# A change to a kernel

A Trainium2 kernel in Tile. Each change is traced through the code before it is run; then its result is given, and at the end why.

## The inputs

From the reference program:

~~~python
D_MODEL = 1024
BATCH = 1
SEQ = 2048
DEPTH = 1
SSM_WIDTH = D_MODEL // 2
SSM_GROUP = 16
SSM_GROUPS = SSM_WIDTH // SSM_GROUP
SSM_STATE = 64
DT_MIN = 1e-3
DT_MAX = 1e-1
LAMBDA_RE_MAX = -1e-4
HGRN_WIDTH = D_MODEL // 2
HGRN_HEAD_DIM = 128
HGRN_HEADS = HGRN_WIDTH // HGRN_HEAD_DIM
HGRN_CHUNK = 64
NORM_EPS = 1e-6
IN_WIDTH = 2 * SSM_WIDTH + 5 * HGRN_WIDTH + 2 * D_MODEL
SPLIT_POINTS = (
    SSM_WIDTH,
    2 * SSM_WIDTH,
    2 * SSM_WIDTH + HGRN_WIDTH,
    2 * SSM_WIDTH + 2 * HGRN_WIDTH,
    2 * SSM_WIDTH + 3 * HGRN_WIDTH,
    2 * SSM_WIDTH + 4 * HGRN_WIDTH,
    2 * SSM_WIDTH + 5 * HGRN_WIDTH,
    2 * SSM_WIDTH + 5 * HGRN_WIDTH + D_MODEL,
)
kernel_name = 'hybrid_s5_hgrn2_gated_block'
~~~

The reference program's inputs, by name, type and shape:

~~~text
x: float32 [1, 2048, 1024]
norm_w: float32 [1, 1024]
w_in: float32 [1, 1024, 5632]
ssm_lambda_re: float32 [1, 32, 64]
ssm_lambda_im: float32 [1, 32, 64]
ssm_b_re: float32 [1, 32, 64, 16]
ssm_b_im: float32 [1, 32, 64, 16]
ssm_c_re: float32 [1, 32, 16, 64]
ssm_c_im: float32 [1, 32, 16, 64]
ssm_d: float32 [1, 32, 16]
ssm_log_dt: float32 [1, 32]
ssm_w_glu: float32 [1, 512, 512]
ssm_b_glu: float32 [1, 512]
hgrn_lb_logits: float32 [2, 512]
hgrn_norm_w: float32 [1, 512]
w_proj_a: float32 [1, 512, 1024]
w_proj_b: float32 [1, 512, 1024]
w_out: float32 [1, 1024, 1024]
final_norm_w: float32 [1024]
~~~

## The kernel

This version passes the check below. Parts that the changes do not touch are left out, as marked.

~~~python
import math
from contextlib import ExitStack
import numpy as np
import concourse.bass as bass
import concourse.tile as tile
from concourse import mybir
from concourse._compat import with_exitstack
from concourse.masks import make_identity
F32 = mybir.dt.float32
F32R = mybir.dt.float32r
I32 = mybir.dt.int32
U8 = mybir.dt.uint8
AF = mybir.ActivationFunctionType
ALU = mybir.AluOpType
PSUM = bass.MemoryType.PSUM
# ... lines 16 to 18 left out
HALF = 1024
NBLK = 2
G = 32
EPS = 1e-6
SL_U, SL_QF, SL_VO, SL_ZB, SL_ZA, SL_GA, SL_GB = 0, 2, 6, 10, 12, 14, 18
# ... lines 24 to 48 left out
):
    nc = tc.nc
    V = nc.vector
# ... lines 52 to 55 left out
    rp = ctx.enter_context(tc.tile_pool(name="rp", bufs=56))
    wpool = ctx.enter_context(tc.tile_pool(name="wpool", bufs=3))
    yp = ctx.enter_context(tc.tile_pool(name="yp", bufs=2))
    sp = ctx.enter_context(tc.tile_pool(name="sp", bufs=5))
    hp = ctx.enter_context(tc.tile_pool(name="hp", bufs=2))
    psd = ctx.enter_context(tc.tile_pool(name="psd", bufs=4, space=PSUM))
    psc = ctx.enter_context(tc.tile_pool(name="psc", bufs=2, space=PSUM))
    psm = ctx.enter_context(tc.tile_pool(name="psm", bufs=1, space=PSUM))
    pss = ctx.enter_context(tc.tile_pool(name="pss", bufs=1, space=PSUM))
    dram = ctx.enter_context(tc.tile_pool(name="dram", bufs=1, space=DRAM))
    w_d = dram.tile([128, G, 128], F32, name="w_d")
    v_d = dram.tile([128, G, 128], F32, name="v_d")
    m_d = dram.tile([128, G, 128], F32, name="m_d")
    el_d = dram.tile([128, G, 32], F32, name="el_d")
    eh_d = dram.tile([128, G, 16], F32, name="eh_d")
    u_d = [[dram.tile([8, 16, 8, 128], F32, name=f"u_d{a}_{i}") for i in range(4)] for a in range(2)]
    y_d = [[dram.tile([8, 16, 8, 128], F32, name=f"y_d{a}_{i}") for i in range(4)] for a in range(2)]
    cs_d = [dram.tile([128, 2, 512], F32, name=f"cs_d{b}") for b in range(8)]
    xo_d = [[dram.tile([128, 1024], F32, name=f"xo_d{p}_{k}") for k in range(2)] for p in range(7)]
    ft_d = {}
    for nm, n in (("sg", 16), ("za", 4), ("zb", 4), ("ya", 4), ("yb", 4), ("mb", 8)):
        for a in range(2):
            for j in range(n):
                ft_d[nm, a, j] = dram.tile([128, HALF], F32, name=f"{nm}_d{a}_{j}")
# ... lines 80 to 84 left out
    def e2(name):
        return sp.tile([128, 192], F32, name=name, tag="e", bufs=2)
    def y4(name):
        return yp.tile([128, 1024], F32, name=name, tag="y")
    def wr4(name):
        return wpool.tile([128, 1024], F32, name=name, tag="wr")
    def wo4(name):
        return wpool.tile([128, 1024], F32R, name=name, tag="wo", bufs=5)
    def wo4f(name):
        return wpool.tile([128, 1024], F32, name=name, tag="wo", bufs=5)
    def h2(name, tag):
        return hp.tile([128, 512], F32, name=name, tag=tag)
    def r2(name, dt=F32R):
        return rp.tile([128, 512], dt, name=name, tag="r")
    def split(raw, hi, lo):
        S.activation(hi, raw, AF.Copy)
        V.tensor_tensor(lo, raw, hi.bitcast(F32), op=ALU.subtract)
# ... lines 102 to 116 left out
    carry_d = [dram.tile([128, 128], F32, name=f"carry_d{h}") for h in range(4)]
# ... lines 118 to 126 left out
    def newton_rsqrt(ssq, n, inv_n, y):
# ... lines 128 to 132 left out
        V.tensor_scalar(v, ssq, inv_n, EPS, op0=ALU.mult, op1=ALU.add)
        V.tensor_scalar(i, v.bitcast(I32), 1, None, op0=ALU.logical_shift_right)
        V.tensor_scalar(y.bitcast(I32), i, -1.0, float(0x5F3759DF), op0=ALU.mult, op1=ALU.add)
        for _ in range(3):
# ... lines 137 to 150 left out
        V.scalar_tensor_tensor(e, p, 1.0, ti.bitcast(F32), op0=ALU.add, op1=ALU.mult)
        V.scalar_tensor_tensor(e, x, -87.0, e, op0=ALU.is_ge, op1=ALU.mult)
    def norm_stats(a, b):
        t0 = a * HALF + b * 512
        c0 = a * 8 + b * 4
        for i in range(4):
            rows = slice(t0 + i * 128, t0 + (i + 1) * 128)
# ... lines 158 to 162 left out
            else:
                xr = y4(f"xr{a}{b}{i}")
# ... lines 165 to 184 left out
    PX = [[None] * NBLK for _ in range(8)]
# ... lines 186 to 191 left out
    def plain_apply(b, k, xr):
        pair = []
        for i in range(2):
            n = f"x{'hl'[i]}{b}{k}"
            if b == 0:
                pair.append(r2(n))
            else:
                tg, own = plain_slots[i * 8 + k]
                pair.append((hp, sp, rp)[own].tile([128, 512], F32R, name=n, tag=tg))
# ... lines 201 to 203 left out
        V.scalar_tensor_tensor(xl, xr, w, xh.bitcast(F32), op0=ALU.mult, op1=ALU.subtract)
        PX[k][b] = (xh, xl)
    X = [[[None] * 4 for _ in range(7)] for _ in range(2)]
    def xprep(a, k, rbs):
        t0 = a * HALF
        xa = y4(f"xa{a}{k}")
        xb = y4(f"xb{a}{k}")
        nc.sync.dma_start(xa, xt[k, :, t0 : t0 + HALF])
        nc.sync.dma_start(xb, xt[k + 4, :, t0 : t0 + HALF])
# ... lines 213 to 215 left out
        def op(p, raw):
            n = f"X{a}{k}{p}"
            if a == 0:
                hi, lo = r2(n + "h"), r2(n + "l")
                split(raw, hi, lo)
                X[a][p][k] = (hi, lo)
            else:
                nc.sync.dma_start(xo_d[p][k // 2][:, (k % 2) * 512 : (k % 2) * 512 + 512], raw)
# ... lines 224 to 233 left out
        V.tensor_tensor(t3, b22, b12, op=ALU.subtract)
        V.tensor_tensor(b12, b12, b11, op=ALU.subtract)
        yield
        V.tensor_tensor(b11, b12, b22, op=ALU.subtract)
# ... lines 238 to 243 left out
        V.tensor_tensor(b21, b21, b11, op=ALU.add)
# ... lines 245 to 248 left out
    def x_load(p, kk):
        raw = y4(f"xq{p}{kk}")
        nc.sync.dma_start(raw, xo_d[p][kk])
        yield
        for i in range(2):
            k = kk * 2 + i
            pair = r2(f"X1{k}{p}h"), r2(f"X1{k}{p}l")
            split(raw[:, i * 512 : i * 512 + 512], *pair)
            X[1][p][k] = pair
            yield
    def load_w(src, shape, name, parts=1):
        raw = wr4("r" + name).rearrange("p (k n) -> p k n", k=shape[1])
# ... lines 261 to 263 left out
        for i in range(0, shape[1], st):
            nc.sync.dma_start(raw[:, i : i + st], src[:, i : i + st])
            split(raw[:, i : i + st], hi[:, i : i + st], lo[:, i : i + st])
        return hi, lo
    def stage_w(src, shape, name):
        raw = wr4("r" + name).rearrange("p (k n) -> p k n", k=shape[1])
        nc.sync.dma_start(raw, src)
        return raw, name, [[], []], [0]
    def split_w(st, n):
        raw, name, res, at = st
        k = raw.shape[1]
# ... lines 275 to 277 left out
        split(raw[:, i : i + n], res[0][:, i : i + n], res[1][:, i : i + n])
        at[0] = i + n
        return res
    rb0 = [None, None]
    def plain_w(sl, wide):
        res = []
        for kh in range(2):
            n = f"w0_{sl}_{kh}"
            raw = wr4("r" + n).rearrange("p (k n) -> p k n", k=4)
# ... lines 287 to 290 left out
            for i in range(2):
                nc.sync.dma_start(raw[:, i * 2 : i * 2 + 2], wi[sl, kh, :, i * 2 : i * 2 + 2])
# ... lines 293 to 296 left out
                split(raw[:, i * 2 : i * 2 + 2], hi, lo)
                res += [(hi[:, k], lo[:, k]) for k in range(2)]
        return res
    def plain(sl, b, w, evac, defer=None, pool=None):
        pool, tg = pool or (psd, "psd")
        ps = {}
        for kh in range(2):
            for ft in range(2):
                tick()
                if kh == 0:
                    ps[ft] = pool.tile([128, 512], F32, name=f"pd_{sl}_{ft}{b}", tag=tg)
                o = ps[ft]
                fs = slice(ft * 128, ft * 128 + 128)
                for k in range(kh * 4, kh * 4 + 4):
# ... lines 311 to 315 left out
                if kh == 1:
# ... lines 317 to 321 left out
                    else:
                        defer.append(done)
                yield
    def w_ops(a, sl):
        n = f"{a}_{sl}"
        if sl in wc_d:
            for p in range(7):
                t = wo4(f"w{n}_{p}")
                nc.sync.dma_start(t.bitcast(F32), wc_d[sl][p])
                yield t
            return
# ... lines 333 to 339 stand in the diff
            t = wo4(f"w{n}_{p}")
            v = t.rearrange("p (i k n) -> p i k n", i=2, k=4)
            split(raw, v[:, 0], v[:, 1])
            if a == 0:
                nc.sync.dma_start(wc_d[sl][p], t.bitcast(F32))
# ... lines 345 to 351 left out
        V.tensor_tensor(s1, a21, a22, op=ALU.add)
        yield t
        V.tensor_tensor(s2_, a11, s1, op=ALU.subtract)
        yield op(2, s2_)
        t = op(3, s1)
        V.tensor_tensor(a11, a11, a21, op=ALU.subtract)
        yield t
        t = op(4, a11)
        V.tensor_tensor(a12, a12, s2_, op=ALU.add)
# ... lines 361 to 364 left out
    def later(f, steps=2):
        post.append([steps, f])
# ... lines 367 to 372 left out
    def strassen(a, slices, ahead=3):
        n = len(slices)
        order = []
        for i in range(n):
            order.append((i, 0))
# ... lines 378 to 381 left out
        gens = [w_ops(a, sl) for sl, _ in slices]
        ops = {}
        st = [dict() for _ in range(n)]
        def fetch(t):
            if t < len(order) and order[t] not in ops:
# ... lines 387 to 393 stand in the diff
            sl, evac = slices[i]
            nm = f"{a}_{sl}"
            z = st[i]
            if p in (0, 1, 3):
                z[p] = psd.tile([128, 512], F32, name=f"pd{nm}_{p}", tag="psd")
# ... lines 399 to 426 left out
    def u_evac(a, i):
        def evac(ft, b, ps, sb):
# ... lines 429 to 434 left out
            nc.scalar.dma_start(u_d[a][f].rearrange("s p g c -> (p g) s c")[:, :, b * 64 : b * 64 + 64], ut)
        return evac
    def cmul_small(dst_re, dst_im, ar, ai, br, bi, t0, t1, eng):
        eng.tensor_tensor(t0, ar, br, op=ALU.mult)
        eng.tensor_tensor(t1, ai, bi, op=ALU.mult)
        eng.tensor_tensor(dst_re, t0, t1, op=ALU.subtract)
        eng.tensor_tensor(t0, ar, bi, op=ALU.mult)
        eng.tensor_tensor(t1, ai, br, op=ALU.mult)
        eng.tensor_tensor(dst_im, t0, t1, op=ALU.add)
    def small_params():
        for i in range(2):
            mf = y4(f"mf{i}")[:, 0:704]
# ... lines 447 to 457 left out
        V.tensor_tensor(df, lb_t, mx.unsqueeze(1).to_broadcast([128, 2, 4]), op=ALU.subtract)
# ... lines 459 to 469 left out
    def ssm_build():
        at = wr4("A1tw")
# ... lines 472 to 483 left out
        V.tensor_tensor(x, lr, dt, op=ALU.mult)
# ... lines 485 to 489 left out
        for _ in range(8):
            V.scalar_tensor_tensor(em, em, 2.0, em, op0=ALU.add, op1=ALU.mult)
        V.scalar_tensor_tensor(e8, em, 2.0, em, op0=ALU.add, op1=ALU.mult)
        for _ in range(2):
            V.scalar_tensor_tensor(e8, e8, 2.0, e8, op0=ALU.add, op1=ALU.mult)
        V.tensor_scalar(r8, e8, 1.0, None, op0=ALU.add)
        yield
        y12, y34 = y4("ang12"), y4("ang34")
        y1, y2, y3, y4_ = y12[:, 0:512], y12[:, 512:1024], y34[:, 0:512], y34[:, 512:1024]
        ang, kk, rr, qq = y1[:, 0:256], y1[:, 256:512], y2[:, 0:256], y2[:, 256:512]
        sn_, cs, tt, cm = y3[:, 0:256], y3[:, 256:512], y4_[:, 0:256], y4_[:, 256:512]
# ... lines 501 to 514 left out
        V.tensor_scalar(rr, rr, 0.25, None, op0=ALU.mult)
        V.tensor_tensor(qq, rr, rr, op=ALU.mult)
# ... lines 517 to 519 left out
        V.scalar_tensor_tensor(sn_, sn_, 1.0, rr, op0=ALU.add, op1=ALU.mult)
# ... lines 521 to 524 left out
        V.tensor_scalar(cs, cs, 1.0, None, op0=ALU.add)
        for _ in range(2):
            yield
            V.scalar_tensor_tensor(tt, sn_, 2.0, cs, op0=ALU.mult, op1=ALU.mult)
            V.scalar_tensor_tensor(cm, sn_, -2.0, sn_, op0=ALU.mult, op1=ALU.mult)
            V.tensor_scalar(cs, cm, 1.0, None, op0=ALU.add)
            V.tensor_copy(sn_, tt)
# ... lines 532 to 534 left out
        s0, k0 = sn3[:, 0, :], cs3[:, 0, :]
        yield
        V.tensor_scalar(q1, em, 1.0, None, op0=ALU.add)
        V.tensor_tensor(ar1, q1, k0, op=ALU.mult)
        V.tensor_tensor(ai1, q1, s0, op=ALU.mult)
        V.tensor_tensor(nr, em, k0, op=ALU.mult)
        V.tensor_tensor(nr, nr, cm0, op=ALU.add)
        V.tensor_tensor(q2, lr, lr, op=ALU.mult)
        V.tensor_tensor(q3, li, li, op=ALU.mult)
        V.tensor_tensor(den, q2, q3, op=ALU.add)
        V.reciprocal(den, den)
        yield
        V.tensor_tensor(q2, nr, lr, op=ALU.mult)
        V.tensor_tensor(q3, ai1, li, op=ALU.mult)
        V.tensor_tensor(q2, q2, q3, op=ALU.add)
        V.tensor_tensor(cfr, q2, den, op=ALU.mult)
        V.tensor_tensor(q2, ai1, lr, op=ALU.mult)
        V.tensor_tensor(q3, nr, li, op=ALU.mult)
        V.tensor_tensor(q2, q2, q3, op=ALU.subtract)
        V.tensor_tensor(cfi, q2, den, op=ALU.mult)
# ... lines 555 to 577 left out
        ELt = wr4("EL").rearrange("p (i g j) -> p i g j", i=2, g=G)
        ELr, ELi = ELt[:, 0], ELt[:, 1]
        EH = wr4("EH")[:, 0:512].rearrange("p (i g j) -> p i g j", i=2, g=G)
# ... lines 581 to 615 left out
        V.tensor_tensor(BB, X1, crb, op=ALU.mult)
        V.tensor_tensor(t3, X2, cib, op=ALU.mult)
        V.tensor_tensor(BB, BB, t3, op=ALU.add)
        yield
        V.tensor_tensor(BS, X2, crb, op=ALU.mult)
        V.tensor_tensor(t3, X1, cib, op=ALU.mult)
        V.tensor_tensor(BS, BS, t3, op=ALU.subtract)
# ... lines 623 to 629 left out
        zt = e2("zt")
        P.memset(zt, 0.0)
        for s in range(1, 8):
            for g0 in range(0, G, 8):
                nc.sync.dma_start(
                    m_d[s * 16 : s * 16 + 16, g0 : g0 + 8, 0 : 16 * s],
                    zt[0:16, 0:128].unsqueeze(1).to_broadcast([16, 8, 128])[:, :, 0 : 16 * s],
                )
        for q in range(4):
            gs = slice(q * 8, q * 8 + 8)
            four = lambda t: t.rearrange("p (g s q) -> p g s q", g=8, s=8)
            C = four(wr4(f"C{q}"))
            Tm = four(y4(f"Tm{q}"))
            W = four(wr4(f"W{q}"))
            sh4 = [128, 8, 8, 16]
            pw = lambda A, lo: A[:, gs, lo : lo + 8].unsqueeze(3).to_broadcast(sh4)
            bv = lambda B: B[:, gs, :].unsqueeze(2).to_broadcast(sh4)
# ... lines 647 to 649 left out
            nc.sync.dma_start(v_d[:, gs, :], C.rearrange("p g t q -> p g (t q)"))
# ... lines 651 to 655 left out
            WT = wr4(f"WT{q}").rearrange("p (g n) -> p g n", g=8)
# ... lines 657 to 673 left out
            nc.sync.dma_start(w_d[:, gs, :], WT)
            dd = sp.tile([16, 8, 16], F32, name=f"dd{q}", tag="e", bufs=2)
            sh = [16, 8, 16]
            V.tensor_tensor(dd, ident[0:16, 0:16].unsqueeze(1).to_broadcast(sh),
                            d_t[:, gs].unsqueeze(2).to_broadcast(sh), op=ALU.mult)
            V.tensor_tensor(KT[:, :, 0:16], KT[:, :, 0:16], dd, op=ALU.add)
            for s in range(8):
                nc.sync.dma_start(m_d[s * 16 : s * 16 + 16, gs, 16 * s : 128], KT[:, :, 0 : 128 - 16 * s])
    def ssm_batch(a, b, wu_pool, vm_pool, py_pool=(pss, "pss")):
        gs = slice(b * 4, b * 4 + 4)
        g0 = (b % 2) * 4
# ... lines 685 to 723 stand in the diff
        for j in range(4):
            mm(ps[:, j, :], Wt[:, j, :], U[:, j, :], start=True, stop=True)
        t1, t2 = flat(T), flat(t4("T_"))
# ... lines 727 to 732 stand in the diff
        if a == 1:
            p0 = small[:, 160 + (b % 2) * 16 : 164 + (b % 2) * 16]
            p1 = small[:, 168 + (b % 2) * 16 : 172 + (b % 2) * 16]
            V.tensor_tensor(p0, hv, C2[:, :, 1], op=ALU.mult)
            V.tensor_tensor(p1[0:64], hv[64:128], S2[64:128, :, 1], op=ALU.mult)
            V.tensor_tensor(p1[64:128], hv[0:64], S2[0:64, :, 1], op=ALU.mult)
# ... lines 739 to 746 left out
        V.tensor_tensor(t1, t2, C2, op=ALU.mult)
        t3 = flat(t4("t3"))
# ... lines 749 to 760 left out
        py = py_pool[0].tile([128, 4, 128], F32, name=f"psy{a}{b}", tag=py_pool[1])
        for j in range(4):
            mm(py[:, j, :], Mt[:, j, :], U[:, j, :], start=True, stop=False)
            mm(py[:, j, :], Vt[:, j, :], Hs[:, j, :], start=False, stop=True)
        S.activation(t1, py, AF.Copy)
        nc.scalar.dma_start(y_d[a][b // 2].rearrange("t p g c -> (t p) g c")[:, g0 : g0 + 4, :], t1)
# ... lines 767 to 784 stand in the diff
        def evac(ft, b, ps, sb):
            f = i * 2 + ft
            s = ps if sb is None else sb
            e = sn(f"e{nm}{a}{f}{b}")
            S.activation(e, s, AF.Sigmoid)
            if nm == "zb":
# ... lines 791 to 820 left out
    def vo_evac(a, h):
        Vt, Og = [None] * 2, [None] * 2
        HT.setdefault((a, h), [None] * 4)[2:] = [Vt, Og]
        def evac(ft, b, ps, sb):
            if sb is None:
                sb = sn(f"vo{a}{h}{ft}{b}")
                S.activation(sb, ps, AF.Copy)
            def turn():
                pool, tg = (psm, "psm") if a else (pss, "pss")
# ... lines 830 to 832 left out
                if ft == 0:
                    Vt[b] = h2(f"V{a}{h}{b}", "V")
                    S.activation(Vt[b], o, AF.Copy)
# ... lines 836 to 846 left out
        return bass.AP(a.tensor, a.offset + off, [list(a.ap[0])] + [list(d) for d in dims])
    def hgrn_block(a, h, b):
        o8 = (h % 2) * 8
        n = f"{a}{h}{b}"
        F, Q = (t[b] for t in HT[a, h][:2])
# ... lines 852 to 860 stand in the diff
        kl = hp.tile([128, 512], F32R, name="kl" + n, tag="t")
        split(KX, kh, kl)
        tot = F
        off = 0
        m = 0
        for lv in range(9):
            if lv == 1:
                r1, h1, k1 = KX[:, 256:512], kh[:, 0:256], kl[:, 0:256]
# ... lines 869 to 874 stand in the diff
                V.copy_predicated(view(Sb, 1, (255, 2), (2, 128)),
# ... lines 876 to 881 stand in the diff
                mm(pf, ones_r, kl, start=False, stop=True)
                sh = [128, 4, 128]
                V.copy_predicated(Sb, masks[:, 0:128].unsqueeze(1).to_broadcast(sh), ps)
            elif lv <= 5:
                ps = psc.tile([128, 2, 2, 64], F32, name=f"sc{n}_{lv}", tag="psc")
                kx = KX[:, (lv % 2) * 256 : (lv % 2) * 256 + 256]
                for w in range(2):
# ... lines 889 to 894 stand in the diff
                V.copy_predicated(
                    view(Sb, m, (256 - m, 2), (2 * m, 128 // m), (1, m)),
                    masks[:, lv * 256 - 128 : lv * 256 + 128].rearrange("p (a j m) -> p a j m", a=2, m=m),
# ... lines 898 to 903 stand in the diff
                        rs, ts = (r, r + m) if hf == 0 else (r + m, r)
                        for c in (hf * 2, hf * 2 + 1):
                            mm(ps[rs : rs + m, c, ts : ts + m], K[:, c * 128 + rs : c * 128 + rs + m],
                               Q[:, c * 128 + ts : c * 128 + ts + m], start=True, stop=True)
                for hf in range(2):
                    for r in range(0, 128, 2 * m):
                        rs, ts = (r, r + m) if hf == 0 else (r + m, r)
# ... lines 911 to 916 stand in the diff
                KT = h2("KT" + n, "x")
                S.activation(KT, ps, AF.Copy)
            if lv == 0:
                V.tensor_tensor(Q, Q, F, op=ALU.mult)
                m = 1
            elif lv <= 7:
# ... lines 923 to 932 left out
                if lv == 1:
                    tb = h2("t" + n, "t")
                nt = tb[:, off : off + nb]
                off += nb
                V.tensor_tensor(nt, tv[:, :, 0], tv[:, :, 1], op=ALU.mult)
                tot = nt
# ... lines 939 to 944 stand in the diff
        st = h2("st" + n, "st")
        pv = None if (a == 0 and b == 0) else (cin if b == 0 else st_prev[0])
        prevs = [None] * 4
        for c in (0, 1, 3, 2):
            prevs[c] = pv
            if pv is None:
                V.tensor_copy(ch(st, c), ch(ps, c))
            else:
                V.scalar_tensor_tensor(ch(st, c), pv, tot[:, c : c + 1], ch(ps, c), op0=ALU.mult, op1=ALU.add)
            pv = ch(st, c)
        st_prev[0] = pv
# ... lines 956 to 961 stand in the diff
            if prevs[c] is not None:
                mm(ch(ps, c), ch(Q, c), prevs[c], start=False, stop=True)
        oo = O
        V.tensor_tensor(oo, ps, O, op=ALU.mult)
        OO[a, h, b] = oo
        for c in range(4):
            i = o8 + b * 4 + c
            S.activation(ch(KT, c), ch(oo, c), AF.Square, accum_out=ssq[:, i : i + 1])
        yield
    def hgrn_core(a, h):
        o8 = (h % 2) * 8
# ... lines 973 to 978 stand in the diff
    def hgrn_fin(a, h, direct=None):
        o8 = (h % 2) * 8
        y = []
        for b in range(NBLK):
            y.append(sn(f"zy{a}{h}{b}"))
            nc.sync.dma_start(y[b], ft_d["zb", a, h][:, b * 512 : b * 512 + 512])
        yield
        for b in range(NBLK):
# ... lines 987 to 991 left out
            ps = psm.tile([128, 512], F32, name=f"py{a}{h}{b}", tag="psm")
# ... lines 993 to 1022 left out
        tiles = [(jj, f, b) for jj in range(4) for b in range(2) for f in range(2)]
# ... lines 1024 to 1061 left out
    def glu_w():
        for i in range(2):
            raw = wr4(f"rg{i}").rearrange("p (k n) -> p k n", k=4)
            nc.sync.dma_start(raw, wg[i])
            for ft in range(2):
                hi = r2(f"gwh{i}{ft}").rearrange("p (k n) -> p k n", k=4)
                lo = r2(f"gwl{i}{ft}").rearrange("p (k n) -> p k n", k=4)
                split(raw[:, :, ft * 128 : ft * 128 + 128], hi, lo)
# ... lines 1070 to 1072 left out
    def glu_prep(a, b):
        bs = slice(b * 512, b * 512 + 512)
        G_, zs = gp[a, b] = [], []
        for k in range(4):
            if k % 2 == 0:
                pair = y4(f"gy{a}{b}{k}")
            r = pair[:, (k % 2) * 512 : (k % 2) * 512 + 512]
            nc.sync.dma_start(r, ft_d["ya", a, k][:, bs])
            z = h2(f"gz{a}{b}{k}", ("K", "x", "st", "t")[k])
            nc.sync.dma_start(z, ft_d["za", a, k][:, bs])
            gh, gl = r2(f"gh{a}{b}{k}"), r2(f"gl{a}{b}{k}")
            split(r, gh, gl)
            V.tensor_tensor(z, z, r, op=ALU.mult)
            G_.append((gh, gl))
            zs.append(z)
            yield
    def glu(a, b, G_, zs):
        for j in range(4):
            ps = psd.tile([128, 512], F32, name=f"pg{a}{b}{j}", tag="psd")
            mac12(ps, glw[j], slice(0, 128), G_)
            t = sn(f"gs{a}{b}{j}")
# ... lines 1094 to 1100 left out
    def merge(a):
        M = Mt_[a] = [[None] * 8 for _ in range(NBLK)]
# ... lines 1103 to 1107 left out
        for jj in range(4):
            wn = [None, None]
            for fb in range(4):
# ... lines 1111 to 1115 left out
                for br in range(2):
                    sg = sn(f"sgl{a}{b}{j}{br}")
                    res.append(sg)
# ... lines 1119 to 1141 left out
    ow = {}
    def out_w(a, nh, kps, pool):
        for kp in kps:
            if pool is None:
                hi, lo = load_w(wo[nh, kp], [128, 2, 512], f"o{a}{nh}{kp}")
                ow[a, nh, kp] = [(hi[:, k], lo[:, k]) for k in range(2)]
                yield
# ... lines 1149 to 1154 stand in the diff
                lo = pool.tile([128, 512], F32R, name=f"lo{a}{nh}{kp}{k}", tag="r")
                split(raw[:, k], hi, lo)
                res.append((hi, lo))
                yield
    def out_proj(a):
        M = Mt_[a]
# ... lines 1161 to 1164 left out
        for nh in range(2):
            fw.append(wpool.tile([128, 512], F32, name=f"fw{a}{nh}", tag="wt", bufs=2))
            nc.sync.dma_start(fw[nh], fnw[0:1, nh * 512 : nh * 512 + 512].partition_broadcast(128))
        def x_load(nh, tt):
            t0 = a * HALF + tt * 128
            hs[nh, tt] = r2(f"hh{a}{nh}{tt}", F32) if nh == 0 else sn(f"hh{a}{nh}{tt}")
            nc.sync.dma_start(hs[nh, tt], xn[t0 : t0 + 128, nh * 512 : nh * 512 + 512])
        def products(nh, kp, tt, o, w):
            ts_ = slice((tt % 4) * 128, (tt % 4) * 128 + 128)
            for k in range(2):
                kk = kp * 2 + k
                mh, ml = M[tt // 4][kk]
                hi, lo = w[k]
                mm(o, mh[:, ts_], hi, start=(kk == 0), stop=False)
                mm(o, mh[:, ts_], lo, start=False, stop=False)
                mm(o, ml[:, ts_], hi, start=False, stop=(kk == 7))
        def add_x(nh, tt, o):
            hh = hs[nh, tt]
            V.tensor_tensor(hh, hh, o, op=ALU.add)
            i = nh * 8 + tt
            S.activation(o, hh, AF.Square, accum_out=fss[:, i : i + 1])
            if nh == 0:
                V.tensor_tensor(hh, hh, fw[0], op=ALU.mult)
        def finish(first, last):
            t2 = slice(first, last + 1)
            if first == last:
# ... lines 1191 to 1195 left out
                for _ in range(3):
# ... lines 1197 to 1201 left out
            for t in range(first, last + 1):
                t0 = a * HALF + t * 128
                for n2 in range(2):
# ... lines 1205 to 1209 left out
                    nc.sync.dma_start(out[t0 : t0 + 128, n2 * 512 : n2 * 512 + 512], h_)
        def wide(nh, batches):
            ps = [None] * 8
            for kp in range(4):
                if kp == 0:
                    for tt in range(8):
                        x_load(nh, tt)
                w = ow[a, nh, kp]
                for tt in range(8):
                    if tt == 1 and kp < 3:
                        run(out_w(a, nh, (kp + 1,), None))
                    if kp == 0:
                        pool, tg = ((psd, "psd"), (psd, "psd"), (psd, "psd"), (psd, "psd"),
                                    (psc, "psc"), (psc, "psc"), (psm, "psm"), (pss, "pss"))[tt]
                        ps[tt] = pool.tile([128, 512], F32, name=f"pf{a}{nh}{tt}", tag=tg)
                    products(nh, kp, tt, ps[tt], w)
                    if kp == 3:
                        add_x(nh, tt, ps[tt])
                        if tt in batches:
# ... lines 1229 to 1242 stand in the diff
                if nh == 1:
# ... lines 1244 to 1253 stand in the diff
                pass
    def step(g, n=1):
        for _ in range(n):
            next(g, None)
    def timed(dense, n, events):
        ev = sorted(events, key=lambda e: e[0])
        i = 0
        for t in range(n):
# ... lines 1262 to 1264 left out
            next(dense, None)
        for _, f in ev[i:]:
            f()
    def heads(a, first, every=35, last=22):
        ev = []
        cores = [hgrn_core(a, h) for h in range(4)]
        fins = [hgrn_fin(a, h, None if a or h < 3 else (lambda b, y: yb_pair(a, 3, b, y))) for h in range(4)]
        for h in range(4):
            t0 = first + every * h
# ... lines 1274 to 1280 stand in the diff
        return ev
    def steps(ev, g, at):
        for t in at:
            ev.append((t, lambda: step(g)))
        ev.append((at[-1], lambda: run(g)))
    def chain(*gens):
        for g in gens:
            yield from g
    vo = lambda a, h: (SL_VO + h, vo_evac(a, h))
# ... lines 1290 to 1296 stand in the diff
        plain_apply(0, 0, x0)
        for k in range(1, 8):
            plain_apply(0, k, plain_load(0, k))
        w_u1 = plain_w(SL_U + 1, False)
        u0, u1 = u_evac(0, 0), u_evac(0, 1)
        wait = []
        run(plain(SL_U, 0, w_u0, u0, wait))
        norm_stats(0, 0)
        g = plain(SL_U + 1, 0, w_u1, u1, wait)
        step(g)
        for k in range(8):
            plain_apply(1, k, plain_load(1, k))
        step(g, 2)
        rb0[0] = norm_bcast(0, 0, norm_diag(0, 0))
        run(g)
# ... lines 1312 to 1316 left out
        step(g, 3)
        run(g)
        w_qf = plain_w(SL_QF, True)
        g = plain(SL_U + 1, 1, w_u1, u1, wait)
        step(g, 3)
        rb0[1] = norm_bcast(0, 1, norm_diag(0, 1))
        run(g)
        for f in wait:
            f()
        w_vo = plain_w(SL_VO, False)
        x0p = [xprep(0, k, rb0) for k in range(4)]
        e_qf, e_vo = qf(0, 0)[1], vo(0, 0)[1]
        small_params()
        g = chain(plain(SL_QF, 0, w_qf, e_qf), plain(SL_VO, 0, w_vo, e_vo), plain(SL_QF, 1, w_qf, e_qf))
        for i in range(12):
            step(g)
            step(x0p[i // 4], 3 if i % 4 == 1 else 2)
# ... lines 1334 to 1352 stand in the diff
        dg1 = {}
        def stats(b):
            norm_stats(1, b)
            dg1[b] = norm_diag(1, b)
        ev = heads(0, 3, 35, 18)
        ev += [(2, lambda: stats(0)), (8, lambda: stats(1)), (13, lambda: bcast(0)), (18, lambda: bcast(1))]
        xg = chain(*[xprep(1, k, rb1) for k in range(4)])
        steps(ev, xg, [20 + (s * 92) // 35 for s in range(36)])
        for i in range(6):
            steps(ev, yb_load(0, i // 2, i % 2), [116 + i, 118 + i])
        xl = [x_load(i // 2, i % 2) for i in range(14)]
        for i in range(12):
            steps(ev, xl[i], [121 + 2 * i, 124 + 2 * i, 125 + 2 * i])
        mb = merge_b(0)
        ev += [(121, lambda: step(mb)), (124, lambda: step(mb))]
        timed(chain(d0, mb), 146, ev)
        s1 = [qf(1, 0), vo(1, 0), zz(1, "zb", 0), gt(1, 0, 0), gt(1, 1, 0), qf(1, 1), vo(1, 1), zz(1, "zb", 1), gt(1, 0, 1),
              gt(1, 1, 1), qf(1, 2), vo(1, 2), (SL_U, u_evac(1, 0)), (SL_U + 1, u_evac(1, 1)), zz(1, "za", 0), qf(1, 3),
# ... lines 1371 to 1378 stand in the diff
        steps(ev, bg_, [8 + (s * 50) // 42 for s in range(43)])
# ... lines 1380 to 1389 stand in the diff
        run(d1)
# ... lines 1391 to 1405 stand in the diff
        mg = merge(0)
        ev += [(4, lambda: step(mg)), (6, lambda: step(mg))]
        tail = chain(lazy(lambda: gl(0, 0)), lazy(lambda: gl(0, 1)), mg, out_proj(0))
        timed(tail, 8 + 16 + 32, ev)
        run(tail)
        ev = []
# ... lines 1412 to 1420 stand in the diff
        timed(tail, 8 + 16 + 16, ev)
        run(tail)
_OUTS = [((1, L, D), "float32")]
def _order(x):
    v = x.reshape(L // 512, 512, D)
    return np.concatenate([v[:, :256], v[:, :255:-1]], axis=1).reshape(L, D)
def _prepare(inp):
# ... lines 1428 to 1435 left out
    cols = {"u": 0, "za": 512, "q": 1024, "f": 1536, "i": 2048, "og": 2560, "zb": 3072, "ga": 3584, "gb": 4608}
# ... lines 1437 to 1447 left out
    for i in range(2):
        parts += two("zb", i)
    for i in range(2):
        parts += two("za", i)
# ... lines 1452 to 1465 left out
    d = {
        "xn": x,
        "xt": c(x.T).reshape(8, 128, L),
        "nw": c(f("norm_w")[0].reshape(8, 128).T),
        "wi": c(wi),
        "lre": c(f("ssm_lambda_re")[0].T),
        "lim": c(f("ssm_lambda_im")[0].T),
# ... lines 1473 to 1476 left out
        "dsk": c(f("ssm_d")[0].T),
        "ldt": c(np.broadcast_to(f("ssm_log_dt")[0][None, :], (128, G))),
        "wg": c(f("ssm_w_glu")[0][grp][:, grp].reshape(4, 128, 2, 256).transpose(2, 1, 0, 3)),
        "bg": c(f("ssm_b_glu")[0][grp].reshape(4, 128).T),
        "lbl": c(f("hgrn_lb_logits").reshape(2, 4, 128).transpose(2, 0, 1)),
        "hnw": c(f("hgrn_norm_w")[0].reshape(4, 128).T),
# ... lines 1483 to 1488 left out
def kernel(**inputs):
    import concourse.bacc as bacc
    from concourse.bass_utils import run_bass_kernel_spmd
    nc = bacc.Bacc("TRN2", target_bir_lowering=False, num_devices=1, dynamic_dma_scratch_size=1024)
    arrays, args = {}, []
    for name, a in _prepare(inputs).items():
        arrays[f"in_{name}_dram"] = a
        args.append(nc.dram_tensor(f"in_{name}_dram", a.shape, mybir.dt.from_np(a.dtype), kind="ExternalInput").ap())
    o = nc.dram_tensor("out_0_dram", (L, D), F32, kind="ExternalOutput")
    args.append(o.ap())
# ... lines 1499 to 1502 left out
~~~

## The check

Each version is built for the chip and then run in the instruction-level simulator with its race detector on. The run must end, and the outputs must be finite and agree with the reference within bounds. A version can fail by a data race, a semaphore race, a deadlock, NaN or inf, wrong values, a read of memory that it has not written, or a refusal by the build. The simulator fills memory that was never written with NaN and refuses most reads of bytes that still belong to an earlier tile. Tile gives a tile its slot at its first write; tiles of one tag take their slots in the order in which the code first writes them, while other ready work may be reordered; a deadlock over slots is found when the kernel is built. The race detector takes semaphore waits and drains, with what follows from them, as order. Queue order serves between TensorE's matmuls and transposes, except in the row-tile case below; on another engine it does not order a compute instruction's write after an earlier compute instruction's read, whatever the distance. It also counts as data races, when nothing orders them, two engines on one PSUM bank and 32-partition quadrant, reads included; two matmuls from different row tiles of one tiling mode into one bank and quadrant; and two Pool instructions in which different Q7 cores both read or both write the same 16 partitions, the cores being counted from each operand's start partition. A wait on an engine's compute instruction covers its earlier compute instructions. Most reads of SBUF or PSUM bytes last written under another tensor's name are refused, padding included.

## Change 1, to the kernel above

~~~diff
--- before.py
+++ after.py
@@ -333,7 +333,7 @@
         if a == 0:
             wc_d[sl] = [dram.tile([128, 1024], F32, name=f"wc{sl}_{p}") for p in range(7)]
         def get(kh):
-            raw = (y4 if a and sl != SL_VO else wr4)(f"rw{n}_{kh}").rearrange("p (k n) -> p k n", k=4)
+            raw = (y4 if a and sl < SL_QF else wr4)(f"rw{n}_{kh}").rearrange("p (k n) -> p k n", k=4)
             nc.sync.dma_start(raw, wi[sl, kh])
             return raw[:, :, 0:128], raw[:, :, 128:256]
         def op(p, raw):
@@ -387,7 +387,7 @@
                 ops[order[t]] = next(gens[order[t][0]])
         for d in range(ahead):
             fetch(d)
-        yield
+            yield
         for t, (i, p) in enumerate(order):
             fetch(t + ahead)
             tick()
@@ -685,39 +685,39 @@
         sh = [128, 4, 8, 16]
         t4 = lambda n: sp.tile(sh, F32, name=f"{n}{a}{b}", tag="s")
         flat = lambda t: t.rearrange("p g a b -> p g (a b)")
-        WU = wu_pool(f"WU{a}{b}").rearrange("p (i g n) -> p i g n", i=2, g=4)
-        VM = vm_pool(f"VM{a}{b}").rearrange("p (i g n) -> p i g n", i=2, g=4)
-        Wt, U = WU[:, 0], WU[:, 1]
-        Vt, Mt = VM[:, 0], VM[:, 1]
-        nc.sync.dma_start(Wt, w_d[:, gs, :])
-        nc.sync.dma_start(U, u_d[a][b // 2][:, :, g0 : g0 + 4, :].rearrange("s p g c -> (s p) g c"))
-        nc.sync.dma_start(Vt, v_d[:, gs, :])
-        nc.sync.dma_start(Mt, m_d[:, gs, :])
-        CC, SS = t4("CC"), t4("SS")
         csv = lambda i: cs_d[b][:, i].rearrange("p (g a b) -> p g a b", g=4, a=8)
-        T = t4("T")
         if a == 0:
             E = sp.tile([128, 4, 48], F32, name=f"E{b}", tag="e", bufs=2)
             nc.sync.dma_start(E[:, :, 0:32], el_d[:, gs, :])
             nc.sync.dma_start(E[:, :, 32:48], eh_d[:, gs, :])
+            yield
+        CC, SS = t4("CC"), t4("SS")
+        T = t4("T")
+        if a == 0:
             lr_ = E[:, :, 0:16].unsqueeze(2).to_broadcast(sh)
             li_ = E[:, :, 16:32].unsqueeze(2).to_broadcast(sh)
             hr_ = E[:, :, 32:40].unsqueeze(3).to_broadcast(sh)
             hi_ = E[:, :, 40:48].unsqueeze(3).to_broadcast(sh)
-            yield
             V.tensor_tensor(CC, lr_, hr_, op=ALU.mult)
             V.tensor_tensor(T, li_, hi_, op=ALU.mult)
             yield
             V.tensor_tensor(CC, CC, T, op=ALU.subtract)
             V.tensor_tensor(SS, lr_, hi_, op=ALU.mult)
-            yield
-            V.tensor_tensor(T, li_, hr_, op=ALU.mult)
-            V.tensor_tensor(SS, SS, T, op=ALU.add)
-            nc.sync.dma_start(csv(0), CC)
-            nc.sync.dma_start(csv(1), SS)
         else:
             nc.sync.dma_start(CC, csv(0))
             nc.sync.dma_start(SS, csv(1))
+        WU = wu_pool(f"WU{a}{b}").rearrange("p (i g n) -> p i g n", i=2, g=4)
+        Wt, U = WU[:, 0], WU[:, 1]
+        nc.sync.dma_start(Wt, w_d[:, gs, :])
+        nc.sync.dma_start(U, u_d[a][b // 2][:, :, g0 : g0 + 4, :].rearrange("s p g c -> (s p) g c"))
+        yield
+        if a == 0:
+            V.tensor_tensor(T, li_, hr_, op=ALU.mult)
+            V.tensor_tensor(SS, SS, T, op=ALU.add)
+        VM = vm_pool(f"VM{a}{b}").rearrange("p (i g n) -> p i g n", i=2, g=4)
+        Vt, Mt = VM[:, 0], VM[:, 1]
+        nc.sync.dma_start(Vt, v_d[:, gs, :])
+        nc.sync.dma_start(Mt, m_d[:, gs, :])
         C2, S2 = flat(CC), flat(SS)
         yield
         ps = pss.tile([128, 4, 128], F32, name=f"psg{a}{b}", tag="pss")
@@ -727,6 +727,9 @@
         V.tensor_tensor(t1, ps, C2, op=ALU.mult)
         V.tensor_tensor(t2[0:64], ps[64:128], S2[64:128], op=ALU.mult)
         V.tensor_tensor(t2[64:128], ps[0:64], S2[0:64], op=ALU.mult)
+        if a == 0:
+            nc.sync.dma_start(csv(0), CC)
+            nc.sync.dma_start(csv(1), SS)
         yield
         V.tensor_tensor(t1, t1, t2, op=ALU.add)
         hv = h0[:, gs]
@@ -767,18 +770,22 @@
         yield
     GE = 2.0 * math.sqrt(2.0 / math.pi)
     def gelu(a, i):
-        ya = wr4(f"ya{a}{i}")
         yy = y4(f"yy{a}{i}").rearrange("p (t c) -> p t c", t=8)
         nc.sync.dma_start(yy, y_d[a][i].rearrange("t p g c -> (p g) t c"))
+        yield
+        ya = wr4(f"ya{a}{i}")
         for i4 in range(4):
             c0 = i4 * 256
             dst = ya[:, c0 : c0 + 256] if i4 % 2 == 0 else ya[:, c0 + 255 : (c0 - 1 if c0 else None) : -1]
             S.activation(dst.rearrange("p (c t) -> p t c", t=8), yy[:, :, i4 * 32 : i4 * 32 + 32], AF.Copy)
         q = yy.rearrange("p t c -> p (t c)")
         S.activation(q, ya, AF.Square)
+        yield
         V.tensor_scalar(q, q, 0.044715, 1.0, op0=ALU.mult, op1=ALU.add)
         V.tensor_tensor(q, q, ya, op=ALU.mult)
+        yield
         S.activation(q, q, AF.Sigmoid, scale=GE)
+        yield
         V.tensor_tensor(ya, ya, q, op=ALU.mult)
         nc.sync.dma_start(ft_d["ya", a, i], ya)
     def silu_evac(nm, a, i):
@@ -852,9 +859,6 @@
         K = h2("K" + n, "K")
         V.tensor_scalar(K, F, -1.0, 1.0, op0=ALU.mult, op1=ALU.add)
         Sb = s_buf[b]
-        if a == 1 and b == 0:
-            cin = e2("ci" + n)[:, 0:128]
-            nc.sync.dma_start(cin, carry_d[h])
         KX = h2("KX" + n, "x")
         V.tensor_tensor(KX, K, Q, op=ALU.mult)
         kh = hp.tile([128, 512], F32R, name="kh" + n, tag="st")
@@ -869,6 +873,7 @@
                 V.tensor_tensor(r1.rearrange("p (a j) -> p a j", a=2), view(K, 0, (257, 2), (2, 128)),
                                 view(Q, 1, (255, 2), (2, 128)), op=ALU.mult)
                 split(r1, h1, k1)
+                yield
                 ps = psc.tile([128, 256], F32, name=f"sc{n}_{lv}", tag="psc")
                 mm(ps, ones_r, h1, start=True, stop=False)
                 mm(ps, ones_r, k1, start=False, stop=True)
@@ -876,6 +881,7 @@
                                   masks[:, 128:384].rearrange("p (a j) -> p a j", a=2),
                                   ps.rearrange("p (a j) -> p a j", a=2))
             elif lv == 0:
+                yield
                 ps = psc.tile([128, 4, 128], F32, name=f"sc{n}_{lv}", tag="psc")
                 pf = ps.rearrange("p c t -> p (c t)")
                 mm(pf, ones_r, kh, start=True, stop=False)
@@ -889,6 +895,7 @@
                     S.activation(kx.rearrange("p (j w m) -> p j w m", w=2, m=m)[:, :, w],
                                  K[:, w * 256 : w * 256 + 256].rearrange("p (j w m) -> p j w m", w=2, m=m)[:, :, w],
                                  AF.Copy)
+                yield
                 for c in range(2):
                     qp = view(Q, c * 128 + m, (256 - m, 2), (2 * m, 64 // m), (1, m))
                     mm(ps[:, :, c, :], ch(kx, c), qp, start=True, stop=True)
@@ -898,6 +905,10 @@
                     ps.rearrange("p a c (j m) -> p a (c j) m", m=m),
                 )
             elif lv <= 7:
+                if lv == 6 and a == 1 and b == 0:
+                    cin = e2("ci" + n)[:, 0:128]
+                    nc.sync.dma_start(cin, carry_d[h])
+                yield
                 ps = psc.tile([128, 4, 128], F32, name=f"sc{n}_{lv}", tag="psc")
                 for hf in range(2):
                     for r in range(0, 128, 2 * m):
@@ -911,6 +922,7 @@
                         S.activation(Sb[rs : rs + m, hf * 2 : hf * 2 + 2, ts : ts + m],
                                      ps[rs : rs + m, hf * 2 : hf * 2 + 2, ts : ts + m], AF.Copy)
             else:
+                yield
                 ps = psm.tile([128, 512], F32, name=f"pk{n}", tag="psm")
                 for c in range(4):
                     nc.tensor.transpose(ch(ps, c), ch(K, c), ident)
@@ -939,6 +951,7 @@
                 m *= 2
             yield
         Vv, O = (t[b] for t in HT[a, h][2:])
+        yield
         ps = psm.tile([128, 512], F32, name=f"pv{n}", tag="psm")
         for c in range(4):
             mm(ch(ps, c), ch(KT, c), ch(Vv, c), start=True, stop=True)
@@ -956,6 +969,7 @@
         if a == 0 and b == NBLK - 1:
             nc.sync.dma_start(carry_d[h], pv)
         yield
+        yield
         ps = psm.tile([128, 512], F32, name=f"po{n}", tag="psm")
         for c in range(4):
             mm(ch(ps, c), Sb[:, c, :], ch(Vv, c), start=True, stop=(prevs[c] is None))
@@ -973,6 +987,8 @@
         gens = [hgrn_block(a, h, b) for b in range(NBLK)]
         for st in range(11):
             for b in range(NBLK):
+                next(gens[b])
+                yield
                 next(gens[b])
                 yield
         newton_rsqrt(ssq[:, o8 : o8 + 8], 8, 1.0 / 128, rso[:, o8 : o8 + 8])
@@ -1149,6 +1165,7 @@
                 continue
             raw = wr4(f"ro{a}{nh}{kp}").rearrange("p (k n) -> p k n", k=2)
             nc.sync.dma_start(raw, wo[nh, kp])
+            yield
             res = ow[a, nh, kp] = []
             for k in range(2):
                 hi = pool.tile([128, 512], F32R, name=f"ho{a}{nh}{kp}{k}", tag="r")
@@ -1229,14 +1246,14 @@
                             finish(batches[tt], tt)
                     if tt % 2:
                         yield
-        def narrow(nh, w):
+        def narrow(nh):
             for tt in range(8):
                 x_load(nh, tt)
                 if nh == 1:
                     V.tensor_scalar(fss[:, tt : tt + 1], fss[:, tt : tt + 1], -0.5 / D, -0.5 * EPS, op0=ALU.mult, op1=ALU.add)
                 o = psd.tile([128, 512], F32, name=f"pf{a}{nh}{tt}", tag="psd")
                 for kp in range(4):
-                    products(nh, kp, tt, o, w[kp])
+                    products(nh, kp, tt, o, ow[a, nh, kp])
                     if kp == 1:
                         yield
                 add_x(nh, tt, o)
@@ -1244,10 +1261,10 @@
                     finish(tt, tt)
                 yield
         if a == 0:
-            yield from narrow(0, [ow[a, 0, kp] for kp in range(4)])
+            yield from narrow(0)
         else:
             yield from wide(0, {})
-        yield from narrow(1, [ow[a, 1, kp] for kp in range(4)])
+        yield from narrow(1)
     def run(*gens):
         for g in gens:
             for _ in g:
@@ -1274,7 +1291,8 @@
             n = last if h == 3 else 22
             for s in range(22):
                 ev.append((t0 + s * n // 22, lambda c=cores[h]: step(c)))
-            ev.append((t0 + n - 1, lambda c=cores[h]: run(c)))
+                ev.append((t0 + s * n // 22 + 0.5, lambda c=cores[h]: step(c)))
+            ev.append((t0 + n - 0.5, lambda c=cores[h]: run(c)))
             for s in (-8 if a == 0 and h == 3 else 0, 1, 2, 3, 4):
                 ev.append((t0 + n + s, lambda f=fins[h]: step(f)))
             ev.append((t0 + n + 4, lambda f=fins[h]: run(f)))
@@ -1290,7 +1308,7 @@
     qf = lambda a, h: (SL_QF + h, qf_evac(a, h))
     zz = lambda a, nm, i: ((SL_ZB if nm == "zb" else SL_ZA) + i, silu_evac(nm, a, i))
     gt = lambda a, br, i: ((SL_GA, SL_GB)[br] + i, gate_evac(a, br, i))
-    with tc.manual_schedule(engines={mybir.EngineType.PE}):
+    with tc.manual_schedule(engines={mybir.EngineType.PE, mybir.EngineType.Activation, mybir.EngineType.DVE, mybir.EngineType.SP}):
         x0 = plain_load(0, 0)
         nc.sync.dma_start(nw_t, nw)
         w_u0 = plain_w(SL_U, True)
@@ -1334,19 +1352,20 @@
             if i % 4 == 3:
                 run(x0p[i // 4])
         run(g)
-        s0 = [zz(0, "zb", 0), gt(0, 0, 0), gt(0, 1, 0), qf(0, 1), vo(0, 1), zz(0, "zb", 1), gt(0, 0, 1), gt(0, 1, 1),
-              qf(0, 2), vo(0, 2), zz(0, "za", 0), gt(0, 0, 2), gt(0, 1, 2), qf(0, 3), vo(0, 3), zz(0, "za", 1),
-              gt(0, 0, 3), gt(0, 1, 3)]
+        s0 = [zz(0, "zb", 0), gt(0, 0, 0), gt(0, 1, 0), zz(0, "zb", 1), qf(0, 1), vo(0, 1), gt(0, 0, 1), gt(0, 1, 1),
+              gt(0, 0, 2), qf(0, 2), vo(0, 2), gt(0, 1, 2), zz(0, "za", 0), gt(0, 0, 3), qf(0, 3), vo(0, 3),
+              zz(0, "za", 1), gt(0, 1, 3)]
         d0 = strassen(0, s0)
         g = plain(SL_VO, 1, w_vo, e_vo)
         step(g, 1)
         step(x0p[3], 2)
         step(g, 1)
-        step(d0)
+        step(d0, 2)
         step(x0p[3], 2)
         step(g, 1)
         run(x0p[3])
         run(g)
+        step(d0)
         rb1 = [None, None]
         def bcast(b):
             rb1[b] = norm_bcast(1, b, dg1[b])
@@ -1371,8 +1390,8 @@
               vo(1, 3), zz(1, "za", 1), gt(1, 0, 2), gt(1, 1, 2), gt(1, 0, 3), gt(1, 1, 3)]
         run(mb)
         d1 = strassen(1, s1)
-        step(d1)
-        ev = heads(1, 17)
+        step(d1, 3)
+        ev = heads(1, 15)
         for i in range(2):
             steps(ev, xl[12 + i], [2 * i - 1, 2 * i + 2, 2 * i + 3])
         bg_ = ssm_build()
@@ -1380,10 +1399,11 @@
         batches = [ssm_batch(0, b, wr4, wr4) for b in range(8)] + [ssm_batch(1, b, wr4, wr4) for b in range(2)]
         for i, g in enumerate(batches):
             t = 62 + 9 * i
-            for d in ((-5, -4, -3, -2) if i < 8 else (-3,)) + (0, 1, 2, 3, 6):
+            for d in ((-7, -4, -3, -2) if i < 8 else (-4, -2)) + (0, 1, 2, 3, 6):
                 ev.append((t + d, lambda g=g: step(g)))
             if i % 2:
-                ev.append(((101, 106, 118, 136, 151)[i // 2], lambda i=i: gelu(i // 8, i // 2 % 4)))
+                t = (98, 105, 116, 134, 150)[i // 2]
+                steps(ev, gelu(i // 8, i // 2 % 4), [t, t + 3, t + 4, t + 5, t + 6])
         steps(ev, glu_prep(0, 0), [146, 147, 148, 149])
         steps(ev, glu_w(), [150, 151, 152, 153])
         timed(d1, 154, ev)
@@ -1391,15 +1411,16 @@
         ev = []
         steps(ev, glu_prep(0, 1), [0, 1, 2, 3])
         for i in range(6):
-            g = ssm_batch(1, i + 2, y4, wr4 if i < 2 else wo4f, (psm, "psm"))
-            t = 6 + i * 7
-            for d in (-3, 0, 1, 2, 3, 6):
+            g = ssm_batch(1, i + 2, y4, wo4f, (psm, "psm"))
+            t = 4 + i * 7
+            for d in (-4, -2, 0, 1, 2, 3, 6):
                 ev.append((t + d, lambda g=g: step(g)))
             if i % 2:
-                ev.append((t + 7, lambda i=i: gelu(1, i // 2 + 1)))
-        steps(ev, out_w(0, 0, range(4), rp), [14 + s for s in range(8)])
-        steps(ev, out_w(0, 1, range(4), rp), [28 + s for s in range(8)])
-        steps(ev, glu_prep(1, 0), [51, 52, 53, 54])
+                steps(ev, gelu(1, i // 2 + 1), [t + 7, t + 10, t + 11, t + 11, t + 12])
+        for kp in range(4):
+            steps(ev, out_w(0, 0, (kp,), rp), [12 + 2 * kp, 15 + 2 * kp, 16 + 2 * kp])
+            steps(ev, out_w(0, 1, (kp,), rp), ([24, 27, 28], [26, 29, 30], [36, 40, 40], [37, 41, 41])[kp])
+        steps(ev, glu_prep(1, 0), [52, 53, 54, 55])
         def lazy(f):
             yield from f()
         gl = lambda a, b: glu(a, b, *gp[a, b])
@@ -1412,9 +1433,11 @@
         steps(ev, glu_prep(1, 1), [0, 1, 2, 3])
         for i in range(8):
             steps(ev, yb_load(1, i // 2, i % 2), [i // 2 + 2, i // 2 + 4])
-        steps(ev, out_w(1, 0, (0,), None), [21])
-        steps(ev, out_w(1, 1, (2, 3), rp), [26, 27, 28, 29])
-        steps(ev, out_w(1, 1, (0, 1), None), [37, 38])
+        steps(ev, out_w(1, 0, (0,), rp), [14, 17, 18])
+        for kp in (2, 3):
+            steps(ev, out_w(1, 1, (kp,), rp), [20 + 2 * kp, 23 + 2 * kp, 24 + 2 * kp])
+        for kp in range(2):
+            steps(ev, out_w(1, 1, (kp,), None), [38 + 2 * kp])
         mg1 = merge(1)
         ev += [(4, lambda: step(mg1)), (6, lambda: step(mg1))]
         tail = chain(lazy(lambda: gl(1, 0)), lazy(lambda: gl(1, 1)), mg1, out_proj(1))
~~~

### Trace

1. The diff in order.
 - `w_ops`: raw tiles of a=1 use tag "y" only for `sl < SL_QF`, else "wr".
 - `strassen`: one `yield` per initial fetch.
 - `ssm_batch`: E (tag "e") first, then CC/SS/T ("s"), WU, VM; the `cs_d` stores move later.
 - `gelu`: becomes a generator; yy ("y") comes before ya ("wr").
 - `hgrn_block`: `cin` ("e") moves to level 6; yields go before the first writes of the PSUM tiles.
 - `hgrn_core`: two `next` per block per round; `heads` adds half-tick events.
 - `out_w`: yield after the DMA; `narrow` looks `ow` up late.
 - `manual_schedule`: adds Activation, DVE and SP to PE.
 - `s0` reordered, `step(d0, 2)` and `step(d1, 3)`, new event times.

2. `manual_schedule`. Four queues now run in code order. If a tile's first write sits ahead of the last use that frees its slot, is there a cycle? Only if that last use is itself behind the blocked instruction on the same queue, or needs, directly or through other queues and slots, the blocked instruction or something behind it there. The tags with few slots are therefore counted in code order: "wr" 3, "y" 2, "e" 2, "s" 5, "wo" 5, "r" 56, psm and pss 1.

3. `strassen`. `ahead=3` now gives three yields before the main loop. `step(d0, 2)` plus `step(d0)` makes three, and `step(d1, 3)` makes three. The dense counts still fit: 22 slices × 7 = 154 for d1. Closed.

4. `hgrn_block`. Printed yields: nine levels × 2 = 18, one before `pv`, two after `st`, one at the end: 22. The core takes 11 rounds × 2 = 22, so the generator does not run out. Core steps: 11 × 2 × 2 = 44; `heads` supplies 22 × 2 = 44, then `run(c)`. Block 1 reads `st_prev[0]` at its next 20, after block 0's next 20 in the same round. Each psc or psm tile is first written, read and left within one step. Half-tick events depend on the left-out comparison in `timed`; sorted order is kept, and any leftover is run by `for _, f in ev[i:]`.

5. `cin`. It is made at next 13 of block 0, core step 24, so t0+12, and last read at next 20, about t0+18.5. With heads at 15+35h: 27–33, 62–68, 97–103, 132–138. E lives from 62+9i−7 to 62+9i−2: 55–60, 64–69, and so on. At most one E and one `cin` share "e": two slots, two tiles. `carry_d` was stored by a=0. Closed.

6. `ssm_batch`, a=0. Steps: E; CC and T products; CC, SS and WU; T, SS and VM: four, matching (-7,-4,-3,-2). For a=1 there are two, matching (-4,-2). CC is read by the delayed `csv` store after `t1`/`t2`, before anything printed overwrites it. `cs_d` is read only by a=1, from tick 130 on. WU of batch 0 reads `w_d` at 59, VM reads `m_d` at 60; `ssm_build` finishes at 58. Data exist under their own names.

7. "wr" in d1. Batch i holds WU and VM to t+6; the next WU comes at t+6, after it in appended order. The a=1 pair is tighter: batch 8 has t=134, batch 9 t=143. WU9 is asked for at 139. Live: WU8 and VM8 (to 140) and the ya of `gelu(0, 3)` (written at 137, stored at 140). That is four against three. Does SP lock up? ya cannot free first, its store being behind WU9 on SP. WU8 and VM8 are freed by the PE matmuls into `py` at 140. Those need Hs and U of batch 8, already issued; the dense products ahead of them use operands fetched three ticks earlier. No SP instruction behind WU9 feeds them, so the wait ends.

8. "y" in the next phase. Batch i+2 asks for WU at t+10, where t=4+7i. Live: WU of batch i+1 (to t+13) and yy of `gelu` (t+7 to t+12). For i=3: WU4 28–38, yy 32–37, WU5 wanted at 35: three against two. SP stops at WU5. yy is freed by `V.tensor_tensor(ya, ya, q...)` at event 37. Is anything ahead of that on ACT or DVE fed by an SP load behind WU5? `out_proj(0)` starts at dense step 24: `x_load(tt)` at 24+2tt, `add_x` at 25+2tt. At 35 `add_x(5)` uses the load from 34. `x_load(6)` is issued at 36 behind WU5, and `add_x(6)` comes at dense 37, after event 37. The raw DMAs at 36 and 37 are split at 40 and 41. So yy frees and SP proceeds.

9. The same for i=1: yy 18–23, WU3 at 21, dense steps 21 and 22 belonging to `merge(0)`. Its load lines are left out. The two early `step(mg)` calls suggest loads run ahead of their use; if a load at dense 21 is used only at 23, that is after event 23. The printed lines do not settle it; this is the remaining doubt.

10. "wr" for the a=1 slices. qf(1,0) and vo(1,0) both use it now, two raws each; three slots must cover the hand-over, and `at` of `ssm_build` comes at 8 with vo's two. Three fits, provided the left-out part of `w_ops` calls `get(1)` after the first operand. The u slices are indices 12 and 13: "y" from about 81 to 95, free again for `gelu` at 98.

11. `gelu` sources: `y_d[0][3]` is stored by batch 7 at 131, read at 134; `y_d[1][3]` at 45, read at 46; `ft_d["ya",1,3]` is stored at 51, read by `glu_prep(1, 0)` from 52. ACT writes ya at t+3 after yy landed.

12. `out_w`. `ow[0,1,2]` is filled at 40 and `ow[0,1,3]` at 41. `narrow(1)` uses kp 0 and 1 at dense 40, kp 2 and 3 at 41, events first, so the late lookup finds both keys. "r": delaying kp 2 and 3 past `narrow(0)` lowers the peak during it by 8 tiles. For a=1, moving (1,0,0) to rp adds 4 "r" tiles and takes 2 from "wo"; `wide` then holds at most 4 of 5 "wo" slots, also with the load at 38 beside kp 3.

13. `s0`. qf(0,1) is index 4, products near 28–35, before head 1 at 38; qf(0,2) index 9, about 63–70, before 73; qf(0,3) index 14, about 98–105, before 108. zb 1 is earlier than before. Nothing is read before its Python value exists.

14. Weighing. No arithmetic changes, and no moved read precedes its writer. The riskiest access is the WU DMA into an occupied "y" slot at 35 under the in-order SP queue; it closes because `ya*q` at event 37 precedes `add_x(6)` at dense 37. A slot deadlock through left-out lines of `merge` is the only serious alternative. The forecast is that it passes.

Verdict before the run: it passes the check (chance of passing: 73 in 100).

### Result

The version passed the check.

## Why change 1 passed

A near version deadlocked:

~~~text
DeadlockException: Deadlock detected!
Tile Q010_1999 (needed by I-2000, InstActivation from kernel.py::821) is waiting for a slot of tag 'Q' of pool 'hp' (bufs=2); all of that tag's slots are held by Q000_849, Q001_1045.
Tile po000_2040 (needed by I-2041, InstMatmult from kernel.py::975) is waiting for a slot of tag 'psm' of pool 'psm' (bufs=1); all of that tag's slots are held by pv001_2002.
If the tiles on a line above must be live at the same time, raise bufs= for their tag or give some of them another tag.
  line 1521, in kernel: with tile.TileContext(nc) as tc:
~~~

From that version to this one:

~~~diff
--- before.py
+++ after.py
@@ -1353,7 +1353,7 @@
                 run(x0p[i // 4])
         run(g)
-        s0 = [zz(0, "zb", 0), gt(0, 0, 0), gt(0, 1, 0), qf(0, 1), vo(0, 1), zz(0, "zb", 1), gt(0, 0, 1), gt(0, 1, 1),
-              qf(0, 2), vo(0, 2), zz(0, "za", 0), gt(0, 0, 2), gt(0, 1, 2), qf(0, 3), vo(0, 3), zz(0, "za", 1),
-              gt(0, 0, 3), gt(0, 1, 3)]
+        s0 = [zz(0, "zb", 0), gt(0, 0, 0), gt(0, 1, 0), zz(0, "zb", 1), qf(0, 1), vo(0, 1), gt(0, 0, 1), gt(0, 1, 1),
+              gt(0, 0, 2), qf(0, 2), vo(0, 2), gt(0, 1, 2), zz(0, "za", 0), gt(0, 0, 3), qf(0, 3), vo(0, 3),
+              zz(0, "za", 1), gt(0, 1, 3)]
         d0 = strassen(0, s0)
         g = plain(SL_VO, 1, w_vo, e_vo)
@@ -1392,5 +1392,5 @@
         d1 = strassen(1, s1)
         step(d1, 3)
-        ev = heads(1, 17)
+        ev = heads(1, 15)
         for i in range(2):
             steps(ev, xl[12 + i], [2 * i - 1, 2 * i + 2, 2 * i + 3])
@@ -1412,5 +1412,5 @@
         steps(ev, glu_prep(0, 1), [0, 1, 2, 3])
         for i in range(6):
-            g = ssm_batch(1, i + 2, y4, wr4 if i < 2 else wo4f, (psm, "psm"))
+            g = ssm_batch(1, i + 2, y4, wo4f, (psm, "psm"))
             t = 4 + i * 7
             for d in (-4, -2, 0, 1, 2, 3, 6):
@@ -1434,8 +1434,9 @@
         for i in range(8):
             steps(ev, yb_load(1, i // 2, i % 2), [i // 2 + 2, i // 2 + 4])
-        steps(ev, out_w(1, 0, (0,), None), [21])
+        steps(ev, out_w(1, 0, (0,), rp), [14, 17, 18])
         for kp in (2, 3):
-            steps(ev, out_w(1, 1, (kp,), rp), [19 + 2 * kp, 22 + 2 * kp, 23 + 2 * kp])
-        steps(ev, out_w(1, 1, (0, 1), None), [37, 38])
+            steps(ev, out_w(1, 1, (kp,), rp), [20 + 2 * kp, 23 + 2 * kp, 24 + 2 * kp])
+        for kp in range(2):
+            steps(ev, out_w(1, 1, (kp,), None), [38 + 2 * kp])
         mg1 = merge(1)
         ev += [(4, lambda: step(mg1)), (6, lambda: step(mg1))]
~~~

The easiest place to break was `hp` tag "Q", two slots, once ACT, DVE and SP keep code order like PE. Head 0 is built by `heads(0, 3, 35, 18)`: its `po` matmuls, which read Q last, are core steps 41 and 43 counted from zero, at 23.5 and 24.5.

The near version had `qf(0, 1)` as slice 3, from about product 21 at seven per slice. Its message shows the outcome. Q010 (I-2000, an activation) waits while Q000 and Q001 hold both slots, and po000 waits for the one psm slot, held by pv001. Q000's printed last reader is po000. The missing link, likely pv001's readers stuck behind work that waits on the blocked activation, is not named.

The new `s0` puts `zz(0, "zb", 1)` ahead of `qf(0, 1)`, so `qf(0, 1)` is slice 4, from about 28, after 24.5. Likewise `qf(0, 2)` is slice 9 (63, after head 1's 59.5) and `qf(0, 3)` slice 14 (98, after 94.5). In the earlier kernel only PE was held to code order, so ACT could take other ready work. The deciding rule, slot by first write in code order, comes from the check's text and the message. The other near hunks were not run separately.

On a chip. No chip run of this version is shown, and a pass in the simulator leaves that open.

The trace in hindsight. No step decided it: step 13 had the products "near 28–35" but tested them only against head 1 starting at 38, not head 0 releasing Q at 24.5. Step 2 left tag "Q" of `hp` out of its count, though it asked the right question about slots.

Step 5, "last read at next 20", is false: `prevs[0]` is `cin`, read by the `po` matmul at next 22, t0+20.5. The windows end at 35.5, 70.5, 105.5 and 140.5; each still meets at most one E. The step's count of "e" was also incomplete: `zt` and `dd` of `ssm_build` use the same tag, and the first `cin` window falls inside ticks 8–58 of `ssm_build`. The printed lines do not place them; the pass settles it for the simulator.

Steps 4, 9 and 10 rested on left-out lines of `timed`, `merge` and `w_ops`; the pass settles their doubts for the simulator. Step 14's "only serious alternative" named `merge`, whereas the near fault lay in Q.

To carry over. When a change puts more engines under manual order, check for each small tag that the next tile's first write comes after the last use (read or write) of the tile whose slot it takes, or that this last use needs, directly or through other queues and slots, neither that write nor anything behind it on its queue; it is not enough that the write comes before its own consumer.
